# A change to a kernel

A Trainium2 kernel in raw Bass. Each change is traced through the code before it is run; then its result is given, and at the end why.

## The inputs

From the reference program:

~~~python
D_MODEL = 1024
BATCH = 1
SEQ = 256
DEPTH = 2
N_MIXERS = 2
N_HGRN_LAYERS = (DEPTH + 1) // 2
N_DSA_LAYERS = DEPTH // 2
HGRN_EXPAND = 128
HGRN_HEADS = D_MODEL // HGRN_EXPAND
HGRN_DK = HGRN_EXPAND
HGRN_DV = D_MODEL // HGRN_HEADS
HGRN_CHUNK = 32
ATT_HEADS = 16
ATT_HEAD_DIM = D_MODEL // ATT_HEADS
ATT_KV_HEADS = 2
ATT_GROUP = ATT_HEADS // ATT_KV_HEADS
IDX_HEADS = 8
IDX_HEAD_DIM = 64
TOPK_MAX = 256
Q_BLOCK = 128
DSA_SPLITS = (ATT_HEADS * ATT_HEAD_DIM, ATT_KV_HEADS * ATT_HEAD_DIM, ATT_KV_HEADS * ATT_HEAD_DIM,
              IDX_HEADS * IDX_HEAD_DIM, IDX_HEAD_DIM, IDX_HEADS)
DSA_IN_WIDTH = sum(DSA_SPLITS)
REL_BUCKETS = 32
REL_MAX_DIST = 128
D_FF = 2816
CONV_WIDTH = 3
EPS = 1e-6
NEG_BIG = -1e30
TINY = 1e-30
N_A_LAYERS = DEPTH // 2
N_B_LAYERS = DEPTH - N_A_LAYERS
CHUNK = 128
GMLP_HALF = 2 * D_MODEL
GMLP_GROUPS = 16
GMLP_GROUP_DIM = GMLP_HALF // GMLP_GROUPS
N_HEADS = 8
QK_NOPE = 128
QK_ROPE = 64
V_DIM = 128
KV_RANK = 256
Q_RANK = 512
def setup_inputs(seed=0):
    out = dict(first_inputs(seed))
    for name, value in second_inputs(seed + 1).items():
        if name != "x":
            out[name + "_2"] = value
    return out
def setup_inputs(seed=0):
    import zlib
    import numpy as np
    out = dict(_drawn_inputs(seed))
    spreads = {}
    factors = {'ffn_conv_b': 2.789,
     'ffn_post_g_2': 3.678,
     'mix_pre_g_2': 2.957,
     'gmlp_ln_g_2': 6.76,
     'gmlp_ln_b_2': 6.932,
     'gmlp_b_s_2': 4.459,
     'kv_norm_g_2': 4.174,
     'kv_a_norm_g_2': 4.549,
     'mla_q_norm_g_2': 8.0}
    for name, (base, spread) in spreads.items():
        noise = np.random.default_rng([zlib.crc32(name.encode()), seed]).standard_normal(out[name].shape)
        drawn = base * np.exp(spread * noise) if base else spread * noise
        out[name] = __import__('jax').numpy.asarray(drawn.astype(out[name].dtype))
    for name, factor in factors.items():
        out[name] = (out[name] * factor).astype(out[name].dtype)
    return out
~~~

## The kernel

This version passes the check below. Parts that the changes do not touch are left out, as marked.

~~~python
from contextlib import ExitStack
import numpy as np
import concourse.bass as bass
from concourse import mybir
ALU = mybir.AluOpType
ACT = mybir.ActivationFunctionType
F32 = mybir.dt.float32
F32R = mybir.dt.float32r
I32 = mybir.dt.int32
AX_X = mybir.AxisListType.X
P = 128
L = 256
TB = L // P
D = 1024
KT = D // P
FF = 2816
NF = FF // P
RING = 6
# ... lines 19 to 30 left out
G2 = 16
# ... lines 32 to 36 left out
VROW = {}
# ... lines 38 to 43 left out
CC = {}
# ... lines 45 to 76 left out
def two_blocks_kernel(nc, T, out):
# ... lines 78 to 141 left out
    with ExitStack() as ctx:
        def sb(name, shape, dt=F32):
            return ctx.enter_context(nc.sbuf_tensor(name, shape, dt))
# ... lines 145 to 149 left out
        x_hi = sb("x_hi", [P, KT, L], F32R)
        x_lo = sb("x_lo", [P, KT, L], F32R)
        h_hi = sb("h_hi", [P, 2, L], F32R)
        h_lo = sb("h_lo", [P, 2, L], F32R)
        H = sb("H", [P, TB, D])
        SQ = sb("SQ", [P, KT, L])
        gs = sb("gs", [P, 2, L])
        sl = sb("sl", [P, 2, L])
# ... lines 158 to 161 left out
        R = sb("R", [P, L])
        R2 = sb("R2", [P, L])
        RT = sb("RT", [P, L])
# ... lines 165 to 170 stand in the diff
        f_r = sb("f_r", [P, 2])
        r_tok = sb("r_tok", [P, 2])
# ... lines 173 to 176 left out
        eps6 = sb("eps6", [P, 1])
# ... lines 178 to 183 left out
        ps = ctx.enter_context(nc.psum_tensor("ps", [P, 8, 512], F32))
# ... lines 185 to 223 left out
        U, V2 = cut(0, G2, L), cut(4 * K1, 2, 2048)
        WS, WST = cut(8 * K1, G2, P), cut(10 * K1, G2, P)
# ... lines 226 to 230 left out
        kr = cut(4 * K1, L)
        cA = cut(4 * K1 + 256, 4, L)
# ... lines 233 to 235 left out
        c_ident = col(cst, CC["ident"], P)
# ... lines 237 to 241 left out
        vcol = lambda name, j: vec[:, VROW[name] + j:VROW[name] + j + 1]
        sq_flat = SQ[:, :, :].rearrange("p a b -> p (a b)")
        gain_rows = {"mid": cut(10 * K1, D), "p2": cut(11 * K1, D), "gp": cut(12 * K1, D), "p3": cut(10 * K1, D),
                     "p4": cut(11 * K1, D), "mp": cut(10 * K1, D), "p5": cut(11 * K1, D)}
        landed = [sem(f"landed{n}") for n in range(RING)]
        hi_done = sem("hi_done")
        lo_done = sem("lo_done")
        used = sem("used")
# ... lines 250 to 253 left out
        def S(name):
            if name not in sems:
                sems[name] = sem(name)
            return sems[name]
# ... lines 258 to 263 left out
        X_TILES = [("hg", 8), ("ffn0", 8), ("ds", 8), ("ffn1", 8), ("ffn2", 8), ("gm", 8), ("ffn3", 8), ("kv", 8), ("kc", 2),
                   ("ffn4", 8), ("ml", 8), ("mq", 4), ("ffn5", 8)]
        INNER = [("kc", 2), ("mq", 4)]
        TURNS = ["hg", "ffn0", "ds", "ffn1", "ffn2", "gm", "ffn3", "kv", "ml", "ffn5"]
        ROWS = TURNS[1:] + ["out"]
        POST = ["p2", "gp", "p3", "p4", "mp", "p5"]
        GAINS_IN = {"mid": 32, "p2": 32, "gp": 48, "p3": 80, "p4": 80, "mp": 112, "p5": 112}
# ... lines 271 to 276 stand in the diff
        def inner(what, n, v):
            i = [m for m, _ in INNER].index(n)
            return S(what), (sum(k for _, k in INNER[:i]) if what == "sq_act" else i) + v
        def once(what, n, per=1, v=1):
            return S(what), per * TURNS.index(n) + v
        def rows_of(n, v):
            return S("h_rows"), 4 * ROWS.index(n) + v
        def tile(what, f, v):
            return S(what), v + NF * (f - 2 if what == "plain_gs" else f)
# ... lines 286 to 289 left out
        def load(sp, c, srcs, n=0, c0=None):
            c0 = c if c0 is None else c0
            s = c0 % RING
            if c0 >= RING:
                sp.wait_ge(lo_done, c - RING + 1)
# ... lines 295 to 298 left out
        def split_hi(act, c0, n=0):
# ... lines 300 to 303 left out
            if c0 >= RING:
                act.wait_ge(used, c0 - RING + 1 + RING * n)
            nc.scalar.activation(w_hi[:, s, :], raw[:, s, :], ACT.Copy).then_inc(hi_done, 1)
        def split_lo(dve, c0, n=0):
# ... lines 308 to 310 left out
            dve.wait_ge(hi_done, c0 + 1 + RING * n)
            nc.vector.tensor_tensor(w_lo[:, s, :], raw[:, s, :], w_hi[:, s, :].bitcast(F32), ALU.subtract)\
                .then_inc(lo_done, 1)
# ... lines 314 to 319 left out
        def feat_tile(pe, o, c0, m0=0, K=KT, n=0, x_wait=None, xk=0):
            s = c0 % RING
            whi, wlo = wv(s, K)
            for k in range(K):
                if x_wait is not None:
                    pe.wait_ge(*x_tiles("x_lo_done", x_wait, k + 1))
                last = mm3(pe, o, whi[:, k, m0:m0 + P], wlo[:, k, m0:m0 + P], x_hi[:, xk + k, :], x_lo[:, xk + k, :],
                           k == 0, k == K - 1)
            return last
        def tok_rows(pe, banks, c0, k, K):
            s = c0 % RING
            for tb in range(TB):
                for hf in range(2):
                    o = ps[:, banks + 2 * tb + hf, :]
                    f = slice(hf * 512, hf * 512 + 512)
                    t = slice(tb * P, tb * P + P)
                    last = mm3(pe, o, x_hi[:, k, t], x_lo[:, k, t], w_hi[:, s, f], w_lo[:, s, f], k == 0, k == K - 1)
            return last
        ENDS = ["hgrn", "ffn0", "dsa", "ffn1", "ffn2", "gmlp", "ffn3", "ffn4", "mla", "ffn5"]
        ORDER = {n: BY_HALF if n in ("hgrn", "ffn0") else BY_ROWS for n in ENDS}
        def out_rows(pe, c0, hi, lo, first, last, name, part=(0, 1, 2, 3)):
            s = c0 % RING
            for i in part:
                tb, hf = ORDER[name][i]
                t = slice(tb * P, tb * P + P)
                f = slice(hf * 512, hf * 512 + 512)
                mm = mm3(pe, ps[:, 4 + 2 * tb + hf, :], hi[:, t], lo[:, t], w_hi[:, s, f], w_lo[:, s, f], first, last)
                if last and i < 3:
                    mm.then_inc(S("acc_bank"), 1)
            return mm
# ... lines 350 to 353 left out
                engine.wait_ge(used, start[name] + size[name])
# ... lines 355 to 368 stand in the diff
            for q in range(4):
                act.wait_ge(*once("turned", n, 4, q + 1))
# ... lines 371 to 380 stand in the diff
            for q in range(4):
                dve.wait_ge(*x_tiles("x_hi_done", n, 2 * q + 2))
                for k in (2 * q, 2 * q + 1):
                    nc.vector.scalar_tensor_tensor(x_lo[:, k, :], ps[:, TURN_BANK[q], (k % 2) * L:(k % 2) * L + L], vcol(*gain(k)),
                                                   x_hi[:, k, :].bitcast(F32), ALU.mult, ALU.subtract).then_inc(S("x_lo_done"), 1)
        def dve_roots(dve, n):
            dve.wait_ge(*once("row_root", n))
            nc.vector.reciprocal(r_tok[:, :], rt[:, :]).then_inc(S("row_r"), 1)
            dve.wait_ge(*once("row_r", n))
            for tb in range(TB):
                d = nc.vector.tensor_scalar(diag[:, tb, :], c_ident, r_tok[:, tb:tb + 1], None, ALU.mult)
            d.then_inc(S("diag_done"), 1)
        R_BANK = {n: {"gm": 0, "kv": 3}.get(n, 7) for n in TURNS}
        def pe_spread(pe, n):
            pe.wait_ge(*once("diag_done", n))
            for tb in range(TB):
                mm = pe.matmul(ps[:, R_BANK[n], tb * P:tb * P + P], ones[:, 0:P], diag[:, tb, :], start=True, stop=True)
            mm.then_inc(S("spread"), 1)
        def dve_spread(dve, n):
            dve.wait_ge(*once("spread", n))
            nc.vector.tensor_copy(R[:, :], ps[:, R_BANK[n], 0:L]).then_inc(S("r_done"), 1)
# ... lines 402 to 407 left out
        def act_root(act, n, src, width):
            act.wait_ge(*inner("sum_done", n, 1))
            nc.scalar.activation(RT[:, :], src, ACT.Sqrt, bias=eps6[:, 0:1], scale=1.0 / width).then_inc(S("root_done"), 1)
# ... lines 411 to 414 left out
        def act_post(act, n, name, factor=1.0):
# ... lines 416 to 423 stand in the diff
                    nc.scalar.activation(f_rt[:, tb:tb + 1], f_sq[:, tb, 1:2], ACT.Sqrt, bias=f_b[:, tb:tb + 1],
                                         scale=1.0 / (D * factor ** 2)).then_inc(S("f_rt"), 1)
        def dve_post(dve, n, name, factor=1.0):
            p = POST.index(n)
# ... lines 428 to 442 stand in the diff
                for hf in range(2):
                    f = slice(hf * 512, hf * 512 + 512)
                    nc.vector.scalar_tensor_tensor(H[:, tb, f], sq_flat[:, tb * D + hf * 512:tb * D + hf * 512 + 512],
                                                   f_r[:, tb:tb + 1], H[:, tb, f], ALU.mult, ALU.add).then_inc(S("h_rows"), 1)
        FN = [f"ffn{f}" for f in range(6)]
        def tile_chunk(c0, i0):
# ... lines 449 to 471 left out
        def ffn_pe(pe, f):
            c0 = start[FN[f]]
            n_ = FN[f]
            conv = f < 2
            gate_read, up_read = ("gate_read", "up_read") if conv else ("plain_gs", "hid")
            def up_part(i, n, i0):
                par = i0 % 2
                c = tile_chunk(c0, i0)
                for what, read in enumerate((gate_read, up_read)):
                    pe.wait_ge(lo_done, c + what + 1 + RING * n)
                    if i0 >= 2:
                        pe.wait_ge(*tile(read, f, i - 1))
# ... lines 484 to 495 stand in the diff
            if f != 4:
                pe_spread(pe, n_)
            up_part(1, 0, 1)
            up_part(2, 0, 2)
            if f != 4:
                pe.wait_ge(*once("r_done", n_))
            down_part(0, 0, 0, c0 + 6)
            with pe.Fori(1, 10) as n:
                for i0 in (3, 4):
                    up_part(2 * n + i0 - 2, n - 1, i0)
# ... lines 506 to 513 stand in the diff
        def ffn_act(act, f):
            c0 = start[FN[f]]
            n_ = FN[f]
            conv = f < 2
            def high(i, par):
                act.wait_ge(*tile("hid", f, i + 1))
                nc.scalar.activation(h_hi[:, par, :], hid[:, par, :], ACT.Copy).then_inc(S("hid_hi"), 1)
            def it(i, n, i0):
                par = i0 % 2
# ... lines 523 to 532 left out
                act.wait_ge(*tile("conv_gs" if conv else "plain_gs", f, i + 1))
# ... lines 534 to 536 left out
                if conv:
                    act.wait_ge(*tile("up_read", f, i + 1))
                    nc.scalar.activation(ua[:, :], us[:, :], ACT.Identity, scale=conv_col(2, f, NF + i),
                                         bias=conv_col("b", f, NF + i)).then_inc(S("up_tap"), 1)
# ... lines 541 to 544 left out
            if f != 4:
                act_roots(act, n_)
            for i in range(3):
                it(i, 0, i)
            with act.Fori(1, 10) as n:
# ... lines 550 to 555 stand in the diff
                split_hi(act, c0 + c + HI_AHEAD)
        def low(dve, f, i, par):
            dve.wait_ge(*tile("hid_hi", f, i))
            nc.vector.tensor_tensor(h_lo[:, par, :], hid[:, par, :], h_hi[:, par, :].bitcast(F32), ALU.subtract)\
                .then_inc(S("hid_lo"), 1)
        def conv_dve(dve, f):
            c0 = start[FN[f]]
            def own(k, i, ins=None):
                if ins is not None:
                    ins.then_inc(S("conv_step"), 1)
                else:
                    dve.wait_ge(S("conv_step"), 3 * i + k + 3 * NF * f)
# ... lines 568 to 576 left out
            def product(i, par):
                own(0, i)
                dve.wait_ge(*tile("silu", f, i))
                nc.vector.tensor_tensor(hid[:, par, :], sl[:, par, :], ua[:, :], ALU.mult).then_inc(S("hid"), 1)
            def it(i, n, i0):
                par = i0 % 2
# ... lines 583 to 585 left out
                nc.vector.tensor_tensor(gs[:, par, :], ps[:, 2 * par, 0:L], R[:, :], ALU.mult).then_inc(S("gate_read"), 1)
# ... lines 587 to 593 left out
                if i0 > 0:
                    product(i, 1 - par)
                own(1, i)
                tap(gs[:, par, :], ga, 2, i).then_inc(S("conv_gs"), 1)
                split_lo(dve, c + 1 + AHEAD, n)
                if i0 > 0:
# ... lines 600 to 606 stand in the diff
            with dve.Fori(1, 10) as n:
                it(2 * n + 1, n - 1, 3)
                it(2 * n + 2, n - 1, 4)
            it(21, 0, 21)
            up_first(NF)
            up_second(NF)
            product(NF, 1)
        def plain_dve(dve, f):
            c0 = start[FN[f]]
            def it(i, n, i0):
                par = i0 % 2
# ... lines 618 to 621 left out
                nc.vector.tensor_tensor(gs[:, par, :], ps[:, 2 * par, 0:L], R[:, :], ALU.mult).then_inc(S("plain_gs"), 1)
                split_lo(dve, c + 1 + AHEAD, n)
                dve.wait_ge(*tile("silu", f, i + 1))
                nc.vector.tensor_tensor(ga[:, :], sl[:, par, :], R[:, :], ALU.mult).then_inc(S("plain_step"), 1)
# ... lines 626 to 629 left out
                dve.wait_ge(S("plain_step"), i + 1 + NF * (f - 2))
                dve.wait_ge(used, gate_at + 1)
                nc.vector.tensor_tensor(hid[:, par, :], ps[:, 2 * par + 1, 0:L], ga[:, :], ALU.mult).then_inc(S("hid"), 1)
# ... lines 633 to 638 left out
        def ffn_dve(dve, f):
            if f != 4:
                dve_roots(dve, FN[f])
                dve_spread(dve, FN[f])
# ... lines 643 to 649 stand in the diff
        oss = sb("oss", [P, 4, 4])
        flat = lambda v: v.rearrange("p a l -> p (a l)")
# ... lines 652 to 659 left out
        def hgrn_pe(pe):
# ... lines 661 to 663 left out
            pe.transpose(ps[:, 0, 0:16], vst[0:16, 0, :], c_ident[0:16, 0:16]).then_inc(S("vec_ps"), 1)
            pe_turn(pe, "hg")
            for t in range(16):
                pe.wait_ge(lo_done, c0 + t + 1)
# ... lines 668 to 671 left out
                feat_tile(pe, ps[:, t % 4, 0:L], c0 + t, x_wait="hg" if t == 0 else None).then_inc(used, 1)
# ... lines 673 to 716 left out
            def value_rows(k):
                c = c0 + 16 + k
                pe.wait_ge(lo_done, c + 1)
                if k == 0:
                    pe.wait_ge(S("vec_own"), 1)
                    pe.wait_ge(*once("r_done", "hg"))
                tok_rows(pe, 4, c, k, KT).then_inc(used, 1)
            def gate_tile(t):
                c = c0 + 24 + t
                pe.wait_ge(lo_done, c + 1)
                if t < 2:
                    pe.wait_ge(S("hg_pd"), 7 + t)
                else:
                    pe.wait_ge(S("hg_g"), t - 1)
                feat_tile(pe, ps[:, (3, 0)[t % 2], 0:L], c).then_inc(used, 1)
# ... lines 732 to 753 left out
            def project(j):
                pe.wait_ge(S("hg_oxlo"), j // 2 + 1)
                pe.wait_ge(lo_done, c0 + 33 + j)
                out_rows(pe, c0 + 32 + j, x_hi[:, j, :], x_lo[:, j, :], j == 0, j == KT - 1, "hgrn").then_inc(used, 1)
# ... lines 758 to 777 left out
        def hgrn_act(act):
# ... lines 779 to 850 left out
            def roots(hg):
                for tb in range(TB):
                    act.wait_ge(S("hg_o"), 2 * hg + tb + 1)
                    for i in range(4):
                        x = nc.scalar.activation(SQ[:, 4 * tb + i, 0:P], ps[:, 4 + 2 * hg + tb, i * P:i * P + P], ACT.Square,
                                                 accum_out=oss[:, 2 * hg + tb, i:i + 1])
# ... lines 857 to 908 left out
        def hgrn_dve(dve):
# ... lines 910 to 927 left out
            def widen(n, g):
# ... lines 929 to 934 left out
                Q, K = blocks(Qd), blocks(kk)
# ... lines 936 to 997 left out
            for t in range(8):
                split_lo(dve, c0 + 24 + t + AHEAD)
                dve.wait_ge(used, c0 + 24 + t + 1)
                nc.vector.tensor_tensor(Gh[:, t, :], ps[:, (3, 0)[t % 2], 0:L], R[:, :], ALU.mult).then_inc(S("hg_g"), 1)
# ... lines 1002 to 1019 left out
        def dve_residual(dve, name, h_sem):
            for i, (tb, hf) in enumerate(ORDER[name]):
                acc_complete(dve, name, i)
                f = slice(hf * 512, hf * 512 + 512)
# ... lines 1024 to 1029 stand in the diff
                    if g >= 2:
                        pe.wait_ge(S("at_lsb"), DSA_COUNT["lsb"] + g - 1)
                    logits(g, ps[:, g % 2, 0:ATT_W]).then_inc(S("at_lps"), 1)
                g = h - 2
                if 0 <= g < NH:
# ... lines 1035 to 1037 left out
                    for m in range(3):
                        mm = pe.transpose(ps[:, 2, m * P:m * P + P], pr[:, g % 4, m * P:m * P + P], c_ident)
                    mm.then_inc(S("at_tps"), 1)
                g = h - 5
                if 0 <= g < NH and g % per == per - 1:
# ... lines 1043 to 1050 stand in the diff
                    t = g // per
                    if g % per == 0 and t >= 1:
# ... lines 1053 to 1057 left out
                    pe.matmul(o[:, 0:P], v(0), pT[:, g % 2, 0:P], start=True, stop=True)
                    pe.matmul(o[:, P:L], v(0), pT[:, g % 2, P:L], start=True, stop=False)
# ... lines 1060 to 1065 stand in the diff
                if 0 <= g < NH and g % per == per - 1:
                    t = g // per
# ... lines 1068 to 1070 left out
                    nc.scalar.activation(oS[:, t % 2, :], ps[:, 3, 0:L], ACT.Copy).then_inc(S(f"{n}_osb"), 1)
                if h < NH:
# ... lines 1073 to 1076 left out
                    nc.scalar.activation(pr[:, h % 4, 0:P], lg[:, h % 2, 0:P], ACT.Exp, bias=s_[:, 0:1], scale=-1.0,
                                         accum_out=s_[:, 2:3]).then_inc(S("at_exp"), 1)
                    nc.scalar.activation(pr[:, h % 4, P:ATT_W], lg[:, h % 2, P:ATT_W], ACT.Exp, bias=s_[:, 1:2], scale=-1.0,
                                         accum_out=s_[:, 3:4]).then_inc(S("at_exp"), 1)
                g = h - 2
                if 0 <= g < NH:
                    act.wait_ge(S("at_tps"), DSA_COUNT["tps"] + g + 1)
                    nc.scalar.activation(pT[:, g % 2, :], ps[:, 2, 0:ATT_W], ACT.Copy).then_inc(S("at_pt"), 1)
                g = h - 4
                if 0 <= g < NH and g % per == per - 1:
                    t = g // per
                    act.wait_ge(S(f"{n}_osb"), t + 1)
                    nc.scalar.activation(x_hi[:, t, :], oS[:, t % 2, :], ACT.Copy).then_inc(S("at_xhi"), 1)
# ... lines 1090 to 1383 left out
        def mid_dve(dve):
            dve_residual(dve, "ffn1", S("h4"))
            dve.wait_ge(S("h4"), 4)
            dve.wait_ge(S("in_gain"), GAINS_IN["mid"])
# ... lines 1388 to 1394 left out
        def gmlp_pe(pe):
            c0 = start["gmlp"]
            pe_turn(pe, "gm")
            for hf in range(2):
                if hf:
                    pe.wait_ge(S("gm_wst"), 4)
                for k in range(KT):
                    c = c0 + 8 * hf + k
                    pe.wait_ge(lo_done, c + 1)
                    if not hf:
                        pe.wait_ge(*x_tiles("x_lo_done", "gm", k + 1))
                    tok_rows(pe, 4 * hf, c, k, KT).then_inc(used, 1)
                    if c == c0 + 5:
                        pe.wait_ge(*x_tiles("x_lo_done", "gm", KT))
                        pe.wait_ge(S("gm_ws"), 1)
                        for g in range(G2):
                            mm = pe.transpose(ps[:, 4 + g // 4, (g % 4) * P:(g % 4) * P + P], WS[:, g, :], c_ident)
                            if g % 4 == 3:
                                mm.then_inc(S("gm_wps"), 1)
            pe.wait_ge(S("gm_v"), 4)
            pe_spread(pe, "gm")
            pe.wait_ge(*once("r_done", "gm"))
            for t in range(16):
                pe.wait_ge(lo_done, c0 + 17 + t)
                if t >= 4:
                    pe.wait_ge(S("gm_us"), t - 3)
                feat_tile(pe, ps[:, t % 4, 0:L], c0 + 16 + t).then_inc(used, 1)
# ... lines 1422 to 1427 stand in the diff
                        pe.wait_ge(S("gm_ln"), 2 * (g // 4) + 2)
                    if g >= 4:
                        pe.wait_ge(S("gm_sv"), g - 3)
                    for tb in range(TB):
                        mm = pe.matmul(ps[:, g % 4, tb * P:tb * P + P], V2[:, tb, g * P:g * P + P], WST[:, g, :],
                                       start=True, stop=True)
                    mm.then_inc(S("gm_sp"), 1)
                if g >= LAG:
# ... lines 1436 to 1442 stand in the diff
            act_roots(act, "gm")
            def values(hf):
                act.wait_ge(used, c0 + 8 + 8 * hf)
                for tb in range(TB):
                    for q in range(2):
                        nc.scalar.activation(V2[:, tb, hf * D + q * 512:hf * D + q * 512 + 512], ps[:, 4 * hf + 2 * tb + q, :],
                                             ACT.Gelu_apprx_tanh, scale=r_tok[:, tb:tb + 1],
                                             accum_out=lnsum[:, tb, 2 * hf + q:2 * hf + q + 1]).then_inc(S("gm_v"), 1)
            for k in range(KT):
                split_hi(act, c0 + k + HI_AHEAD)
            for b in range(4):
                act.wait_ge(S("gm_wps"), b + 1)
                nc.scalar.activation(WST[:, 4 * b:4 * b + 4, :].rearrange("p a b -> p (a b)"), ps[:, 4 + b, :], ACT.Copy)\
                    .then_inc(S("gm_wst"), 1)
            act.wait_ge(*once("row_r", "gm"))
            split_hi(act, c0 + 8 + HI_AHEAD)
            values(0)
            for k in range(1, KT):
                split_hi(act, c0 + 8 + k + HI_AHEAD)
            values(1)
            for t in range(16):
                split_hi(act, c0 + 16 + t + HI_AHEAD)
                act.wait_ge(S("gm_us"), t + 1)
                nc.scalar.activation(U[:, t, :], gs[:, t % 2, :], ACT.Gelu_apprx_tanh).then_inc(S("gm_u"), 1)
# ... lines 1467 to 1473 left out
                if t == 3:
                    act.wait_ge(S("gm_var"), 2)
                    for tb in range(TB):
                        nc.scalar.activation(lnst[:, tb, 3:4], lnst[:, tb, 2:3], ACT.Sqrt, bias=eps5[:, 0:1], scale=1.0 / 2048)\
                            .then_inc(S("gm_std"), 1)
            for g in range(G2):
# ... lines 1480 to 1486 stand in the diff
            nc.vector.tensor_tensor(WS, WS, c_tri.unsqueeze(1).broadcast_to([P, G2, P]), ALU.mult).then_inc(S("gm_ws"), 1)
            dve_roots(dve, "gm")
            for k in range(16):
                split_lo(dve, c0 + k + AHEAD)
            dve_spread(dve, "gm")
            def means():
                dve.wait_ge(S("gm_v"), 8)
# ... lines 1494 to 1548 left out
        def act_inner(act, n, K, width, gain, free, squares):
            for j in range(K):
                act.wait_ge(S(f"{n}_c"), j + 1)
                nc.scalar.activation(squares[:, j, :], cA[:, j, :], ACT.Square).then_inc(S("sq_act"), 1)
            act.wait_ge(used, free)
            for j in range(K):
                nc.scalar.activation(x_hi[:, j, :], cA[:, j, :], ACT.Copy, scale=vcol(gain, j)).then_inc(S("x_hi_done"), 1)
# ... lines 1556 to 1571 left out
        def kv_pe(pe):
            c0 = start["kv"]
            pe_turn(pe, "kv")
            for t in range(3):
                pe.wait_ge(lo_done, c0 + t + 1)
                feat_tile(pe, ps[:, t, 0:L], c0 + t, x_wait="kv" if t == 0 else None).then_inc(used, 1)
                if t == 1:
                    pe_spread(pe, "kv")
            pe.wait_ge(S("kept"), 4)
            pe_sum(pe, "kc", ps[:, 7, 0:L], 2, gs)
            pe_rope(pe, "kv", 0, kr, 3)
            for h in range(NH_M):
                c = c0 + 3 + h // 4
                if h % 4 == 0:
                    pe.wait_ge(lo_done, c + 1)
# ... lines 1587 to 1590 left out
                mm = feat_tile(pe, ps[:, h % 4, 0:L], c, m0=(h % 4) * P, K=2, x_wait="kc" if h == 0 else None)
# ... lines 1592 to 1599 left out
            for n in range(2):
                c = c0 + 5 + n
                pe.wait_ge(lo_done, c + 1)
# ... lines 1603 to 1609 left out
        def kv_act(act):
            c0 = start["kv"]
            act_turned(act, "kv", lambda j: ("kv_norm_g_2", j), c0)
            act_roots(act, "kv")
            for q in range(4):
                act.wait_ge(*x_tiles("x_lo_done", "kv", 2 * q + 2))
                nc.scalar.activation(SQ[:, 2 * q:2 * q + 2, :].rearrange("p a l -> p (a l)"), ps[:, TURN_BANK[q], :], ACT.Copy)\
                    .then_inc(S("kept"), 1)
            for t in range(3):
                split_hi(act, c0 + t + HI_AHEAD)
            act_inner(act, "kc", 2, 256, "kv_a_norm_g_2", c0 + 3, gs)
            for n in range(2):
# ... lines 1622 to 1629 left out
        def kv_dve(dve):
            c0 = start["kv"]
            dve_roots(dve, "kv")
            dve_spread(dve, "kv")
            for t in range(3):
                split_lo(dve, c0 + t + AHEAD)
                dve.wait_ge(used, c0 + t + 1)
                x = nc.vector.tensor_tensor(cA[:, t, :] if t < 2 else kr, ps[:, t, 0:L], R[:, :], ALU.mult)
                x.then_inc(S("kc_c") if t < 2 else S("kv_rin"), 1)
            dve.wait_ge(S("kv_rin"), 1)
            dve_inner(dve, "kc", 2, "kv_a_norm_g_2")
            dve_rope(dve, "kv", 0, kr, 3)
            for h in range(NH_M):
# ... lines 1643 to 1650 left out
        def mla_pe(pe):
            c0 = start["mla"]
            pe_turn(pe, "ml")
            for t in range(4):
                pe.wait_ge(lo_done, c0 + t + 1)
                feat_tile(pe, ps[:, t, 0:L], c0 + t, x_wait="ml" if t == 0 else None).then_inc(used, 1)
                if t == 1:
                    pe_spread(pe, "ml")
            pe.wait_ge(*once("r_done", "ml"))
            pe_sum(pe, "mq", ps[:, 7, 0:L], 4, SQ)
            for t in range(12):
                c = c0 + 4 + t // 2
                if t % 2 == 0:
                    pe.wait_ge(lo_done, c + 1)
                if t >= 4:
                    pe.wait_ge(S("ml_q"), t - 3)
                mm = feat_tile(pe, ps[:, t % 4, 0:L], c, m0=(t % 2) * P, K=4, x_wait="mq" if t == 0 else None)
# ... lines 1668 to 1678 left out
        def mla_act(act):
            c0 = start["mla"]
            act_turned(act, "ml", lambda j: ("mix_pre_g_2", 8 + j), c0)
            act_roots(act, "ml")
            for t in range(4):
                split_hi(act, c0 + t + HI_AHEAD)
            act_inner(act, "mq", 4, 512, "mla_q_norm_g_2", c0 + 4, SQ)
# ... lines 1686 to 1692 stand in the diff
            dve_spread(dve, "ml")
            for t in range(4):
                split_lo(dve, c0 + t + AHEAD)
                dve.wait_ge(used, c0 + t + 1)
                nc.vector.tensor_tensor(cA[:, t, :], ps[:, t, 0:L], R[:, :], ALU.mult).then_inc(S("mq_c"), 1)
# ... lines 1698 to 1752 left out
        def _(pool):
# ... lines 1754 to 1774 left out
            def gain(n, src):
                pool.dma_start(gain_rows[n], src.broadcast_to([P, D])).then_inc(S("in_gain"), 16)
            pool.wait_ge(*rows_of("ffn1", 4))
            gain("mid", T["final_norm"].rearrange("(a d) -> a d", a=1))
            gain("p2", T["ffn_post_g_2"][0, 0:1])
            pool.wait_ge(*rows_of("ffn2", 4))
            pool.dma_start(WS, T["gmlp_w_s_2"][0].rearrange("g t c -> t g c")).then_inc(S("in_ws"), 16)
# ... lines 1782 to 1788 left out
            pool.wait_ge(*rows_of("ffn3", 4))
            gain("p3", T["ffn_post_g_2"][0, 1:2])
            gain("p4", T["ffn_post_g_2"][1, 0:1])
            pool.wait_ge(*rows_of("kv", 4))
            gain("mp", T["mix_post_g_2"][1:2, :])
            pool.wait_ge(*rows_of("ml", 4))
            gain("p5", T["ffn_post_g_2"][1, 1:2])
        @block.scalar
        def _(act):
            hgrn_act(act)
            act_turned(act, "ffn0", lambda j: ("ffn_norm", j), start["ffn0"])
            ffn_act(act, 0)
            dsa_act(act)
# ... lines 1802 to 1820 stand in the diff
            act_post(act, "p5", "ffn5", 0.5)
# ... lines 1822 to 1887 left out
~~~

## The check

Each version is built for the chip and then run in the instruction-level simulator with its race detector on. The run must end, and the outputs must be finite and agree with the reference within bounds. A version can fail by a data race, a semaphore race, a deadlock, NaN or inf, wrong values, a read of memory that it has not written, or a refusal by the build. The simulator fills memory that was never written with NaN and refuses most reads of bytes that still belong to an earlier tile.

## Change 1, to the kernel above

~~~diff
--- before.py
+++ after.py
@@ -165,6 +165,7 @@
         diag = sb("diag", [P, TB, P])
         ss = sb("ss", [P, 2])
         rt = sb("rt", [P, 2])
+        warm = sb("warm", [P, 1])
         f_sq = sb("f_sq", [P, 2, 2])
         f_b = sb("f_b", [P, 2])
         f_rt = sb("f_rt", [P, 2])
@@ -271,6 +272,7 @@
         BY_HALF = [(0, 0), (1, 0), (0, 1), (1, 1)]
         BY_ROWS = [(0, 0), (0, 1), (1, 0), (1, 1)]
         TURN_BANK = (4, 6, 5, 7)
+        NORMED = ["ffn2", "gm", "ffn3", "kv", "ml", "ffn5"]
         def x_tiles(what, n, v):
             names = [m for m, _ in X_TILES]
             return S(what), sum(k for _, k in X_TILES[:names.index(n)]) + v
@@ -355,14 +357,21 @@
         def pe_turn(pe, n):
             if n == "hg":
                 pe.wait_ge(S("in_x"), 16)
+            early = n in NORMED
+            if early:
+                pe.wait_ge(*rows_of(n, 2))
+                for k in range(KT):
+                    turn_block(pe, k, 0)
             for q in range(4):
                 if n != "hg":
                     pe.wait_ge(*rows_of(n, 4 if q > 1 else 2 if n in ("ffn0", "ds") else 3))
                 for k in (2 * q, 2 * q + 1):
-                    for tb in range(TB):
-                        mm = pe.transpose(ps[:, TURN_BANK[q], (k % 2) * L + tb * P:(k % 2) * L + tb * P + P],
-                                          H[:, tb, k * P:k * P + P], c_ident)
+                    for tb in range(1 if early else 0, TB):
+                        mm = turn_block(pe, k, tb)
                 mm.then_inc(S("turned"), 1)
+        def turn_block(pe, k, tb):
+            return pe.transpose(ps[:, TURN_BANK[k // 2], (k % 2) * L + tb * P:(k % 2) * L + tb * P + P],
+                                H[:, tb, k * P:k * P + P], c_ident)
         def act_turned(act, n, gain, free):
             if free:
                 act.wait_ge(used, free)
@@ -371,10 +380,17 @@
                 for k in (2 * q, 2 * q + 1):
                     nc.scalar.activation(x_hi[:, k, :], ps[:, TURN_BANK[q], (k % 2) * L:(k % 2) * L + L], ACT.Copy,
                                          scale=vcol(*gain(k))).then_inc(S("x_hi_done"), 1)
+        def row_square(act, tb):
+            nc.scalar.activation(sq_flat[:, tb * D:tb * D + D], H[:, tb, :], ACT.Square, accum_out=ss[:, tb:tb + 1])\
+                .then_inc(S("row_sq"), 1)
+        def early_square(act, n):
+            act.wait_ge(*rows_of(n, 2))
+            row_square(act, 0)
+        def root_table(act):
+            nc.scalar.activation(warm[:, :], eps6[:, :], ACT.Sqrt)
         def act_roots(act, n):
-            for tb in range(TB):
-                nc.scalar.activation(sq_flat[:, tb * D:tb * D + D], H[:, tb, :], ACT.Square, accum_out=ss[:, tb:tb + 1])\
-                    .then_inc(S("row_sq"), 1)
+            for tb in range(1 if n in NORMED else 0, TB):
+                row_square(act, tb)
             act.wait_ge(*once("row_sq", n, 2, 2))
             nc.scalar.activation(rt[:, :], ss[:, :], ACT.Sqrt, bias=eps6[:, 0:1], scale=1.0 / D).then_inc(S("row_root"), 1)
         def dve_turned(dve, n, gain):
@@ -416,8 +432,8 @@
             p = POST.index(n)
             for i, (tb, hf) in enumerate(BY_ROWS):
                 acc_complete(act, name, i)
-                nc.scalar.activation(sq_flat[:, tb * D + hf * 512:tb * D + hf * 512 + 512], ps[:, 4 + 2 * tb + hf, :], ACT.Square, accum_out=f_sq[:, tb, hf:hf + 1])\
-                    .then_inc(S("f_sq"), 1)
+                nc.scalar.activation((gs, sl)[hf].rearrange("p a l -> p (a l)"), ps[:, 4 + 2 * tb + hf, :], ACT.Square,
+                                     accum_out=f_sq[:, tb, hf:hf + 1]).then_inc(S("f_sq"), 1)
                 if hf:
                     act.wait_ge(S("f_sq"), 4 * p + i + 1)
                     act.wait_ge(S("f_b"), 2 * p + tb + 1)
@@ -428,15 +444,15 @@
             g = gain_rows[n]
             for tb in range(TB):
                 for hf in range(2):
+                    if not hf and not tb:
+                        dve.wait_ge(S("in_gain"), GAINS_IN[n])
                     dve.wait_ge(S("f_sq"), 4 * p + 2 * tb + hf + 1)
+                    f = slice(hf * 512, hf * 512 + 512)
+                    nc.vector.tensor_tensor(sq_flat[:, tb * D + hf * 512:tb * D + hf * 512 + 512], ps[:, 4 + 2 * tb + hf, :], g[:, f],
+                                            ALU.mult).then_inc(S("f_gain"), 1)
                     if not hf:
                         nc.vector.tensor_scalar(f_b[:, tb:tb + 1], f_sq[:, tb, 0:1], 1.0 / (D * factor ** 2), 1e-6 / factor ** 2,
                                                 ALU.mult, ALU.add).then_inc(S("f_b"), 1)
-                    if not hf and not tb:
-                        dve.wait_ge(S("in_gain"), GAINS_IN[n])
-                    f = slice(hf * 512, hf * 512 + 512)
-                    nc.vector.tensor_tensor(sq_flat[:, tb * D + hf * 512:tb * D + hf * 512 + 512], ps[:, 4 + 2 * tb + hf, :], g[:, f],
-                                            ALU.mult).then_inc(S("f_gain"), 1)
                 dve.wait_ge(S("f_rt"), 2 * p + tb + 1)
                 linked(dve, nc.vector.reciprocal(f_r[:, tb:tb + 1], f_rt[:, tb:tb + 1]))
                 dve.wait_ge(S("f_gain"), 4 * p + 2 * tb + 2)
@@ -484,12 +500,14 @@
                     mm = feat_tile(pe, ps[:, 2 * par + what, 0:L], c + what,
                                    x_wait=n_ if i0 == 0 and what == 0 else None)
                     mm.then_inc(used, 1)
-            def down_part(i, n, i0, c):
-                pe.wait_ge(lo_done, c + 1 + RING * n)
-                pe.wait_ge(*tile("hid_lo", f, i + 1))
+            def down_part(i, n, i0, c, part=(0, 1, 2, 3)):
+                if 0 in part:
+                    pe.wait_ge(lo_done, c + 1 + RING * n)
+                    pe.wait_ge(*tile("hid_lo", f, i + 1))
                 par = i0 % 2
-                mm = out_rows(pe, c, h_hi[:, par, :], h_lo[:, par, :], i0 == 0, i0 == NF - 1, n_)
-                mm.then_inc(used, 1)
+                mm = out_rows(pe, c, h_hi[:, par, :], h_lo[:, par, :], i0 == 0, i0 == NF - 1, n_, part)
+                if 3 in part:
+                    mm.then_inc(used, 1)
             if f != 4:
                 pe_turn(pe, n_)
             up_part(0, 0, 0)
@@ -506,8 +524,13 @@
                     down_part(2 * n + i0 - 4, n - 1, i0 - 2, tile_chunk(c0, i0) + 2)
             up_part(21, 0, 21)
             down_part(19, 0, 19, c0 + 63)
-            down_part(20, 0, 20, c0 + 64)
-            down_part(21, 0, 21, c0 + 65)
+            if conv:
+                down_part(20, 0, 20, c0 + 64)
+                down_part(21, 0, 21, c0 + 65)
+            else:
+                for tb in range(TB):
+                    down_part(20, 0, 20, c0 + 64, (2 * tb, 2 * tb + 1))
+                    down_part(21, 0, 21, c0 + 65, (2 * tb, 2 * tb + 1))
         def conv_col(name, f, tile):
             return vec[:, bass.ds(VROW["ffn_conv_w" if name != "b" else "ffn_conv_b"]
                                   + (f * 132 + name * 44 if name != "b" else f * 44) + tile, 1)]
@@ -550,6 +573,7 @@
                 it(2 * n + 1, n - 1, 3)
                 it(2 * n + 2, n - 1, 4)
             it(21, 0, 21)
+            root_table(act)
             act.wait_ge(used, c0 + 64)
             high(21, 1)
             for c in (64, 65):
@@ -600,7 +624,7 @@
                     low(dve, f, i, 1 - par)
                 dve.wait_ge(used, gate_at + 1)
                 nc.vector.tensor_tensor(us[:, :], ps[:, 2 * par + 1, 0:L], R[:, :], ALU.mult).then_inc(S("up_read"), 1)
-                if i0 > 1:
+                if 1 < i0 < NF - 1:
                     split_lo(dve, c + 2 + AHEAD, n)
             for i in range(3):
                 it(i, 0, i)
@@ -643,7 +667,7 @@
             (conv_dve if f < 2 else plain_dve)(dve, f)
             dve.wait_ge(used, start[FN[f]] + 64)
             low(dve, f, NF, 1)
-            for c in (64, 65):
+            for c in (63, 64, 65) if f < 2 else (64, 65):
                 split_lo(dve, start[FN[f]] + c + AHEAD)
         vst = cut(10 * K1, VSTAGES, P)
         lbt = sb("lbt", [P, 4, KT])
@@ -1024,6 +1048,8 @@
                 nc.vector.tensor_tensor(H[:, tb, f], H[:, tb, f], ps[:, 4 + 2 * tb + hf, :], ALU.add).then_inc(h_sem, 1)
         DSA_COUNT = {"lps": 8, "lsb": 16, "mn": 16, "exp": 32, "tps": 16, "pt": 16, "ops": 8, "xhi": 8, "xlo": 8}
         def att_pe(pe, n, NH, per, c_out, logits, value):
+            def out_part(t, part=(0, 1, 2, 3)):
+                return out_rows(pe, c_out + t, x_hi[:, t, :], x_lo[:, t, :], t == 0, t == KT - 1, "mla", part)
             for h in range(-1, NH + 5):
                 g = h + 1
                 if g < NH:
@@ -1043,8 +1069,10 @@
                     t = g // per
                     pe.wait_ge(lo_done, c_out + t + 1)
                     pe.wait_ge(S("at_xlo"), DSA_COUNT["xlo"] + t + 1)
-                    out_rows(pe, c_out + t, x_hi[:, t, :], x_lo[:, t, :], t == 0, t == KT - 1, {"da": "dsa", "ma": "mla"}[n])\
-                        .then_inc(used, 1)
+                    if t < KT - 2:
+                        out_part(t).then_inc(used, 1)
+                    else:
+                        out_part(t, (0, 1))
                 g = h - 3
                 if 0 <= g < NH:
                     pe.wait_ge(S("at_pt"), DSA_COUNT["pt"] + g + 1)
@@ -1060,6 +1088,8 @@
                     mm = pe.matmul(o[:, P:L], v(1), pT[:, g % 2, L:L + P], start=False, stop=True)
                     if g % per == per - 1:
                         mm.then_inc(S("at_ops"), 1)
+            out_part(KT - 2, (2, 3)).then_inc(used, 1)
+            out_part(KT - 1, (2, 3)).then_inc(used, 1)
         def att_act(act, n, NH, per, c_out):
             for h in range(NH + 5):
                 g = h - 4
@@ -1422,6 +1452,8 @@
             pe.wait_ge(S("gm_us"), 16)
             pe.wait_ge(S("gm_v"), 8)
             LAG = 2
+            def out_part(k, part=(0, 1, 2, 3)):
+                return out_rows(pe, c0 + 32 + k, x_hi[:, k % KT, :], x_lo[:, k % KT, :], k == 0, k == G2 - 1, "gmlp", part)
             for g in range(G2 + LAG):
                 if g < G2:
                     if g % 4 == 0:
@@ -1436,7 +1468,12 @@
                     k = g - LAG
                     pe.wait_ge(lo_done, c0 + 33 + k)
                     pe.wait_ge(S("gm_glo"), k + 1)
-                    out_rows(pe, c0 + 32 + k, x_hi[:, k % KT, :], x_lo[:, k % KT, :], k == 0, k == G2 - 1, "gmlp").then_inc(used, 1)
+                    if k < G2 - 2:
+                        out_part(k).then_inc(used, 1)
+                    else:
+                        out_part(k, (0, 1))
+            out_part(G2 - 2, (2, 3)).then_inc(used, 1)
+            out_part(G2 - 1, (2, 3)).then_inc(used, 1)
         def gmlp_act(act):
             c0 = start["gmlp"]
             act_turned(act, "gm", lambda j: ("mix_pre_g_2", j), c0)
@@ -1480,7 +1517,9 @@
                 split_hi(act, c0 + 32 + g + HI_AHEAD)
                 act.wait_ge(S("gm_g"), g + 1)
                 nc.scalar.activation(x_hi[:, g % KT, :], hid[:, g % 2, :], ACT.Copy).then_inc(S("gm_ghi"), 1)
+            root_table(act)
             act_post(act, "gp", "gmlp")
+            early_square(act, "ffn3")
         def gmlp_dve(dve):
             c0 = start["gmlp"]
             dve.wait_ge(S("in_ws"), 16)
@@ -1686,7 +1725,9 @@
             for n in range(6):
                 split_hi(act, c0 + 4 + n + HI_AHEAD)
             att_act(act, "ma", NH_M, 1, c0 + 10)
+            root_table(act)
             act_post(act, "mp", "mla")
+            early_square(act, "ffn5")
         def mla_dve(dve):
             c0 = start["mla"]
             dve_roots(dve, "ml")
@@ -1802,19 +1843,23 @@
             act_turned(act, "ffn1", lambda j: ("ffn_norm", 8 + j), start["ffn1"])
             ffn_act(act, 1)
             mid_act(act)
+            early_square(act, "ffn2")
             act_turned(act, "ffn2", lambda j: ("ffn_pre_g_2", j), start["ffn2"])
             ffn_act(act, 2)
             act_post(act, "p2", "ffn2", 0.5)
+            early_square(act, "gm")
             gmlp_act(act)
             act_turned(act, "ffn3", lambda j: ("ffn_pre_g_2", 8 + j), start["ffn3"])
             ffn_act(act, 3)
             act_post(act, "p3", "ffn3", 0.5)
+            early_square(act, "kv")
             kv_act(act)
             act.wait_ge(used, start["ffn4"])
             for k in range(KT):
                 nc.scalar.activation(x_hi[:, k, :], SQ[:, k, :], ACT.Copy, scale=vcol("ffn_pre_g_2", 16 + k)).then_inc(S("x_hi_done"), 1)
             ffn_act(act, 4)
             act_post(act, "p4", "ffn4", 0.5)
+            early_square(act, "ml")
             mla_act(act)
             act_turned(act, "ffn5", lambda j: ("ffn_pre_g_2", 24 + j), start["ffn5"])
             ffn_act(act, 5)
~~~

### Trace

1. Inventory of the diff, in order.
- `warm` is a new [128,1] SBUF tensor.
- `NORMED` lists ffn2, gm, ffn3, kv, ml, ffn5.
- `pe_turn` gains an early pass: after `rows_of(n, 2)`, all eight tb=0 transposes go to `TURN_BANK`; tb=1 follows under the old waits. `turn_block` holds the transpose.
- `row_square`, `early_square` and `root_table` are new; they touch `sq_flat`, `ss`, `row_sq` and `warm`.
- `act_post` squares go to `gs`/`sl`, no longer to `sq_flat`.
- `dve_post` issues the gain product before `f_b`.
- `down_part` takes `part`; plain FFN ends run tb=0 of chunks 64 and 65, then tb=1.
- The conv DVE moves the split of chunk 63+AHEAD from `it(21)` to after `low`.
- `att_pe` and `gmlp_pe` postpone parts (2,3) of their last two chunks.
- Calls to `root_table` and `early_square` are added on the scalar queue.

2. `warm` and `root_table`. The input `eps6` is [128,1] fp32 in SBUF, the output likewise, so both are legal for ScalarE. Nobody reads `warm`. The writer of `eps6` is in left-out lines, but `act_roots(act, "hg")`-style roots already use it as bias before the first FFN ends. It holds 4 bytes per partition.

3. Conv split move. Could PE starve before `used` reaches c0+64? That value needs down chunk c0+63, so `lo_done` c0+64. `it(21)` has gate chunk c0+61 and still splits up to 62+AHEAD through `split_lo(dve, c + 1 + AHEAD, n)`. AHEAD is not printed. However, `up_part(0, 0, 0)` needs two split chunks and precedes `pe_spread`, while DVE runs `dve_spread` before its first FFN split. Hence AHEAD is at least 2, and chunks 63 and 64 are ready. Chunk 65 is split at the latest after `low`, before PE needs it for tile 21. The total count of splits is unchanged: 63, 64, 65 replace one inside plus two outside.

4. Plain FFN tail. Tile 20 (0,1), tile 21 (0,1), tile 20 (2,3), tile 21 (2,3). With `last` only for tile 21, `acc_bank` receives i=0, 1, 2 in that order, and the final `used` comes on part 3. Banks 4 and 5 complete first, 6 and 7 afterwards. Tile 20 reads h_hi parity 0 and tile 21 parity 1, so neither slot is replaced between the halves. `high(21, 1)` needs `used` c0+64, which tile 19 supplies. No cycle.

5. `act_post` into `gs`/`sl`. For an FFN, the first accumulator bank is complete only after `hid_lo` 22, hence after the last SiLU and `ga` product had read `gs` and `sl`. Later DVE writers of `gs` come after `f_sq` waits. The shapes are 2*256 = 512 columns against a 512-column bank: equal.

6. `dve_post` reorder. The gain product still waits `f_sq` of its own bank, so VectorE does not read a bank while ScalarE squares it. `f_b` waits the same count. For p2 (p=0): `f_sq` 1, gain on bank 4, `f_b`; `f_sq` 2, gain on bank 5; `f_rt` 1; reciprocal; `f_gain` 2; two H writes raising `h_rows` by 2. Only then does tb=1 begin: `f_sq` 3, gain reading `ps[:, 4 + 2 * tb + hf, :]` = bank 6, then bank 7, and the last two H writes.

7. `early_square(act, "gm")`. It waits for `h_rows` to rise by 2. Those increments come from the very instructions that read `sq_flat[:, 0:1024]` and write H[:, 0]. The overwrite of columns 0 to 1023 is ordered; tb=1 uses columns 1024 onwards. `row_sq` still totals two per turn. Since `act_turned` waits for all four `turned`, the tb=1 square follows four rows.

8. `pe_turn(pe, "gm")`, the new early pass. Which banks does it write after only two rows?
- `TURN_BANK = (4, 6, 5, 7)` indexed by `k // 2`.
- k=0,1 go to bank 4; k=2,3 to bank 6; k=4,5 to bank 5; k=6,7 to bank 7.
- The tb=0 columns are 0:128 and 256:384 of each bank.
- The post accumulators for tb=1 are exactly banks 6 and 7, full width 512.

Question: does anything make PE wait until banks 6 and 7 have been evacuated? The only wait in front of the eight early blocks is `pe.wait_ge(*rows_of(n, 2))`. By step 6, DVE raises that count before it issues its reads of banks 6 and 7. The `rows_of(n, 3)` wait, which implied both tb=1 gain products through `dve.wait_ge(S("f_gain"), 4 * p + 2 * tb + 2)`, now stands after the early writes. PE's own order finishes the matmuls into 6 and 7 but says nothing about the readers.

So PE's transpose of k=2 into bank 6, columns 0:128, is unordered with VectorE's `tensor_tensor` over bank 6, columns 0:512. ScalarE's Square of banks 6 and 7 is likewise not covered: `act_post` for tb=1 needs `acc_complete` and proceeds apart from `h_rows`. This is the same memory, and also the same bank in all four quadrants, which the Trainium skill on PSUM calls a collision for two different engines. If PE gets there first, the product for rows 128 to 255 is also made from transposed H.

9. Does the first NORMED turn, ffn2, already meet this? Its predecessor is `mid_dve`, which runs `dve_residual` and waits `h4` 4 before producing rows, so all four accumulators had been read there. Its row order is in left-out lines. The ffn2 turn closes; the gm turn, after `act_post(act, "p2", ...)`, does not. kv after p3, ml after p4, ffn3 after gp and ffn5 after mp repeat the pattern.

10. `gmlp_pe` tail. k=14 and 15 read `x_hi` slots 6 and 7, with no overwrite between halves. `used` is held at c0+46 until the loop ends, while ScalarE at g=15 wants `used` c0+42+HI_AHEAD before `gm_ghi` 16. This is safe for HI_AHEAD up to 4 and would cycle at 5; the value is not printed. It lies after the gm turn anyway.

11. `att_pe` tail. The hard-coded "mla" only selects `ORDER`, which is BY_ROWS for dsa too. `acc_bank` order is kept. The ring question is the same as in step 10 and equally unprinted.

12. Weighing. The bank 6/7 conflict rests wholly on printed lines: early tb=0 transposes reach all four turn banks, but two rows only certify that banks 4 and 5 are free. No schedule adds an ordering edge. The tail deadlock depends on an unseen constant. Forecast: the race detector reports PE writing PSUM bank 6 (or 7) against the tb=1 reads of the post-norm, first at the gm turn.

Verdict before the run: it fails with a data race (chance of passing: 4 in 100).

### Result

The version failed with a data race.

~~~text
PsumBankConflict: PSUM bank conflict (core 0): PE WRITE(ps) and the earlier Activation READ(ps) both use PSUM bank 6, partitions 0-31, and nothing orders them: the earlier instruction is Activation instruction #699 and engine PE is only synchronized with Activation instructions through #698.
Prior Instruction I-2093 : ACT Activation wait:S[acc_bank]>=15 out=[dt.float32@gs_set:[[512, 128], [1, 512]], dt.float32@f_sq_set+2:[[4, 128], [1, 1]]] in=[dt.float32@ps_set+3072:[[4096, 128], [1, 512]], 0, 1, 0] func=ActivationFunctionType.Square  update:S[f_sq]++1
Current Instruction I-9167 :  PE Matmult out=[dt.float32@ps_set+3072:[[4096, 128], [1, 128]]] in=[dt.float32@cst_set:[[961, 128], [1, 128]], dt.float32@H_set+256:[[2048, 128], [1, 128]]] start_tensor_calc=True stop_tensor_calc=True is_transpose=True tile_size=(128, 128) tile_position=(0, 0) 
~~~

## Trying a fix

Step 8 found this fault. PE's write is the k=2 early block into `ps_set+3072`, bank 6; Activation instruction #699 is the p2 square behind `acc_bank` 15, hence i=2. The early pass must keep to banks 4 and 5, which two rows release at every post-norm turn.

~~~diff
--- before.py
+++ after.py
@@ -361,5 +361,5 @@
             if early:
                 pe.wait_ge(*rows_of(n, 2))
-                for k in range(KT):
+                for k in (0, 1, 4, 5):
                     turn_block(pe, k, 0)
             for q in range(4):
@@ -367,5 +367,5 @@
                     pe.wait_ge(*rows_of(n, 4 if q > 1 else 2 if n in ("ffn0", "ds") else 3))
                 for k in (2 * q, 2 * q + 1):
-                    for tb in range(1 if early else 0, TB):
+                    for tb in range(1 if early and q % 2 == 0 else 0, TB):
                         mm = turn_block(pe, k, tb)
                 mm.then_inc(S("turned"), 1)
~~~

Blocks 0, 1, 4 and 5 fill banks 4 and 5 after two rows; blocks 2, 3, 6 and 7 write banks 6 and 7 after three or four, by when both tb=1 gain products have followed their squares. Each turn still issues sixteen transposes and four `turned` increments. The postponed parts remain a risk: the gmlp ring may close a cycle on the unprinted `HI_AHEAD`. Passing is likely. Chance of passing: 83 in 100.

The patched version passed the check.

The run confirms that with four early blocks no order is missing, and that the postponed tails and the moved conv split, both kept, end without a deadlock; none of these hunks was tested alone, and the patched version was not run on a chip. The patch cures the fault. It gives up half of the early pass: the tb=0 blocks of k=2, 3, 6 and 7 again wait for three or four rows.

## Why change 1 failed

The deciding rule is the message's: accesses of two engines to one PSUM bank on the same 32 partitions need an order, whichever columns they touch. Before the change every transpose of a turn after a post-norm followed `rows_of(n, 3)` or 4, which follow both tb=1 products and, through `f_sq`, both squares. The Trainium skill on PSUM says the hardware does not arbitrate, raises `PSUM_COLLISION` and corrupts reads, so a run on a chip could end with that error and wrong values.

The trace in hindsight. The forecast was right. Steps 6 and 8 decided it, setting `h_rows` 2 ahead of the tb=1 reads beside the `TURN_BANK` order; the run stopped at the gm turn that step 9 picked. The reported partner is ScalarE's Square; step 8 led with VectorE but listed both. Step 3 had to bound the unprinted `AHEAD` from other waits, and steps 10 and 11 left their ring question open on the unprinted `HI_AHEAD`. The patched version keeps the postponed tails and the moved conv split and passed, so the cycle suspected in step 10 does not close with the constant in use. Step 5 tested `gs` and `sl` only for FFN ends; the passing run reports no conflict at the gmlp and mla ends either.

To carry over. When PE work is started earlier on a partial count, list every PSUM bank and group of 32 partitions it writes, and check that some wait in front of it orders it after the last earlier access there by both ScalarE and VectorE, not just after the data it consumes.
